# Start-up load pacing, an early square-root activation, later weight-split steps in the top-k rounds, and the residual reload split into column blocks

A Trainium2 kernel in raw Bass, reviewed for correctness before it was run.

## The reference

~~~python
import math
import jax, jax.numpy as jnp
from jax import lax
import numpy as np
D_MODEL = 2048
BATCH = 1
SEQ = 512
DEPTH = 1
RNN_WIDTH = D_MODEL // 2
RNN_BLOCKS = 16
RNN_BLOCK_DIM = RNN_WIDTH // RNN_BLOCKS
CONV_WIDTH = 4
LRU_C = 8.0
N_HEADS = 8
HEAD_DIM = 128
ATTN_WIDTH = N_HEADS * HEAD_DIM
IDX_HEADS = 16
IDX_DIM = 64
INDEX_TOPK_MAX = 256
Q_BLOCK = 64
D_FF = 4 * D_MODEL
NORM_EPS = 1e-6
SPLITS = (RNN_WIDTH, RNN_WIDTH, ATTN_WIDTH, ATTN_WIDTH, ATTN_WIDTH,
          IDX_HEADS * IDX_DIM, IDX_DIM, IDX_HEADS, D_MODEL, D_MODEL)
D_IN = sum(SPLITS)
SPLIT_OFFSETS = tuple(int(o) for o in np.cumsum(SPLITS)[:-1])
kernel_name = 'hybrid_rglru_dsa_gated_block'
def rms_norm(x, g):
    xf = x.astype(jnp.float32)
    y = xf * lax.rsqrt(jnp.mean(xf * xf, axis=-1, keepdims=True) + NORM_EPS)
    return (y * g.astype(jnp.float32)).astype(x.dtype)
def causal_depthwise_conv(x, w, b):
    S = x.shape[1]
    xp = jnp.pad(x, ((0, 0), (CONV_WIDTH - 1, 0), (0, 0)))
    y = b
    for j in range(CONV_WIDTH):
        y = y + w[j] * xp[:, j:j + S]
    return y
def block_diag_linear(x, w, b):
    B, S, C = x.shape
    xb = x.reshape(B, S, RNN_BLOCKS, RNN_BLOCK_DIM)
    y = jnp.einsum('bsnd,nde->bsne', xb, w).reshape(B, S, C)
    return y + b
def rg_lru(x, w_r, b_r, w_i, b_i, lam):
    xf = x.astype(jnp.float32)
    r = jax.nn.sigmoid(block_diag_linear(xf, w_r.astype(jnp.float32), b_r.astype(jnp.float32)))
    i = jax.nn.sigmoid(block_diag_linear(xf, w_i.astype(jnp.float32), b_i.astype(jnp.float32)))
    log_a = -LRU_C * r * jax.nn.softplus(-lam.astype(jnp.float32))
    a = jnp.exp(log_a)
    mult = jnp.sqrt(-jnp.expm1(2.0 * log_a))
    u = mult * i * xf
    def combine(left, right):
        a1, b1 = left
        a2, b2 = right
        return a1 * a2, a2 * b1 + b2
    _, h = lax.associative_scan(combine, (a, u), axis=1)
    return h.astype(x.dtype)
def dsa_sparse_attention(q, k, v, iq, ik, iw, slopes):
    B, S = q.shape[0], q.shape[1]
    n_keys = S
    topk = min(INDEX_TOPK_MAX, n_keys // 4)
    n_blocks = S // Q_BLOCK
    key_pos = jnp.arange(S, dtype=jnp.int32)
    idx_scale = IDX_DIM ** -0.5
    w_scale = IDX_HEADS ** -0.5
    attn_scale = HEAD_DIM ** -0.5
    def one_block(blk):
        start = blk * Q_BLOCK
        qb = lax.dynamic_slice_in_dim(q, start, Q_BLOCK, axis=1)
        iqb = lax.dynamic_slice_in_dim(iq, start, Q_BLOCK, axis=1)
        iwb = lax.dynamic_slice_in_dim(iw, start, Q_BLOCK, axis=1)
        q_pos = start + jnp.arange(Q_BLOCK, dtype=jnp.int32)
        logits = jnp.einsum('bqhd,bsd->bqhs', iqb, ik).astype(jnp.float32) * idx_scale
        index_score = jnp.einsum('bqhs,bqh->bqs', jax.nn.relu(logits),
                                 iwb.astype(jnp.float32) * w_scale)
        causal = key_pos[None, :] <= q_pos[:, None]
        index_score = jnp.where(causal[None], index_score, -jnp.inf)
        _, sel = lax.top_k(index_score, topk)
        k_sel = jax.vmap(lambda kk, ii: kk[ii])(k, sel)
        v_sel = jax.vmap(lambda vv, ii: vv[ii])(v, sel)
        s = jnp.einsum('bqhd,bqkhd->bhqk', qb, k_sel).astype(jnp.float32) * attn_scale
        dist = (q_pos[None, :, None] - sel).astype(jnp.float32)
        s = s - slopes[None, :, None, None] * dist[:, None]
        valid = sel <= q_pos[None, :, None]
        s = jnp.where(valid[:, None], s, -jnp.inf)
        p = jax.nn.softmax(s, axis=-1).astype(v.dtype)
        o = jnp.einsum('bhqk,bqkhd->bqhd', p, v_sel)
        return o.reshape(B, Q_BLOCK, N_HEADS * HEAD_DIM)
    out = lax.map(one_block, jnp.arange(n_blocks, dtype=jnp.int32))
    return out.transpose(1, 0, 2, 3).reshape(B, S, N_HEADS * HEAD_DIM)
def setup_inputs(seed: int = 0) -> dict:
    key = jax.random.key(seed)
    ks = jax.random.split(key, 20)
    f32 = jnp.float32
    def nrm(k, shape, fan_in):
        return jax.random.normal(k, shape, f32) * (fan_in ** -0.5)
    x = jax.random.normal(ks[0], (BATCH, SEQ, D_MODEL), f32)
    norm_mix_g = 1.0 + 0.02 * jax.random.normal(ks[1], (DEPTH, D_MODEL), f32)
    w_in = nrm(ks[2], (DEPTH, D_MODEL, D_IN), D_MODEL)
    conv_w = nrm(ks[3], (DEPTH, CONV_WIDTH, RNN_WIDTH), CONV_WIDTH)
    conv_b = 0.02 * jax.random.normal(ks[4], (DEPTH, RNN_WIDTH), f32)
    w_rg_r = nrm(ks[5], (DEPTH, RNN_BLOCKS, RNN_BLOCK_DIM, RNN_BLOCK_DIM), RNN_BLOCK_DIM)
    b_rg_r = 0.02 * jax.random.normal(ks[6], (DEPTH, RNN_WIDTH), f32)
    w_rg_i = nrm(ks[7], (DEPTH, RNN_BLOCKS, RNN_BLOCK_DIM, RNN_BLOCK_DIM), RNN_BLOCK_DIM)
    b_rg_i = 0.02 * jax.random.normal(ks[8], (DEPTH, RNN_WIDTH), f32)
    u = jax.random.uniform(ks[9], (DEPTH, RNN_WIDTH), f32, 0.9, 0.999)
    a0 = u ** (1.0 / LRU_C)
    lru_lambda = jnp.log(a0) - jnp.log1p(-a0)
    w_branch_rnn = nrm(ks[10], (DEPTH, RNN_WIDTH, D_MODEL), RNN_WIDTH)
    w_branch_attn = nrm(ks[11], (DEPTH, ATTN_WIDTH, D_MODEL), ATTN_WIDTH)
    w_out = nrm(ks[12], (DEPTH, D_MODEL, D_MODEL), D_MODEL)
    norm_mlp_g = 1.0 + 0.02 * jax.random.normal(ks[13], (DEPTH, D_MODEL), f32)
    w_mlp_up = nrm(ks[14], (DEPTH, D_MODEL, D_FF), D_MODEL)
    w_mlp_down = nrm(ks[15], (DEPTH, D_FF, D_MODEL), D_FF)
    norm_final_g = 1.0 + 0.02 * jax.random.normal(ks[16], (D_MODEL,), f32)
    return {'x': x, 'norm_mix_g': norm_mix_g, 'w_in': w_in, 'conv_w': conv_w,
            'conv_b': conv_b, 'w_rg_r': w_rg_r, 'b_rg_r': b_rg_r, 'w_rg_i': w_rg_i,
            'b_rg_i': b_rg_i, 'lru_lambda': lru_lambda, 'w_branch_rnn': w_branch_rnn,
            'w_branch_attn': w_branch_attn, 'w_out': w_out, 'norm_mlp_g': norm_mlp_g,
            'w_mlp_up': w_mlp_up, 'w_mlp_down': w_mlp_down, 'norm_final_g': norm_final_g}
def reference(x, norm_mix_g, w_in, conv_w, conv_b, w_rg_r, b_rg_r, w_rg_i, b_rg_i,
              lru_lambda, w_branch_rnn, w_branch_attn, w_out, norm_mlp_g,
              w_mlp_up, w_mlp_down, norm_final_g):
    B, S, _ = x.shape
    slopes = 2.0 ** (-8.0 * jnp.arange(1, N_HEADS + 1, dtype=jnp.float32) / N_HEADS)
    h = x
    for l in range(DEPTH):
        u = rms_norm(h, norm_mix_g[l])
        proj = u @ w_in[l]
        (rx, rgate, q, k, v, iq, ik, iw, gate_a, gate_b) = jnp.split(proj, SPLIT_OFFSETS, axis=-1)
        xc = causal_depthwise_conv(rx, conv_w[l], conv_b[l])
        ya = rg_lru(xc, w_rg_r[l], b_rg_r[l], w_rg_i[l], b_rg_i[l], lru_lambda[l]) * jax.nn.gelu(rgate)
        yb = dsa_sparse_attention(q.reshape(B, S, N_HEADS, HEAD_DIM),
                                  k.reshape(B, S, N_HEADS, HEAD_DIM),
                                  v.reshape(B, S, N_HEADS, HEAD_DIM),
                                  iq.reshape(B, S, IDX_HEADS, IDX_DIM), ik, iw, slopes)
        mixed = (jax.nn.sigmoid(gate_a) * (ya @ w_branch_rnn[l])
                 + jax.nn.sigmoid(gate_b) * (yb @ w_branch_attn[l]))
        h = h + mixed @ w_out[l]
        u = rms_norm(h, norm_mlp_g[l])
        h = h + jnp.square(jax.nn.relu(u @ w_mlp_up[l])) @ w_mlp_down[l]
    return rms_norm(h, norm_final_g)
_drawn_inputs = setup_inputs
def setup_inputs(seed=0):
    import zlib
    import numpy as np
    out = dict(_drawn_inputs(seed))
    spreads = {}
    factors = {'b_rg_r': 48.384, 'b_rg_i': 36.994, 'norm_mlp_g': 3.154, 'norm_final_g': 8.465}
    for name, (base, spread) in spreads.items():
        noise = np.random.default_rng([zlib.crc32(name.encode()), seed]).standard_normal(out[name].shape)
        drawn = base * np.exp(spread * noise) if base else spread * noise
        out[name] = __import__('jax').numpy.asarray(drawn.astype(out[name].dtype))
    for name, factor in factors.items():
        out[name] = (out[name] * factor).astype(out[name].dtype)
    return out
~~~

## The kernel before

This version passed the check below.

Parts that the change does not touch are left out, as marked.

~~~python
import numpy as np
import concourse.bass as bass
from concourse import mybir
F32 = mybir.dt.float32
F32R = mybir.dt.float32r
ACT = mybir.ActivationFunctionType
ALU = mybir.AluOpType
AX = mybir.AxisListType
P = 128
S = 512
D = 2048
RNN = D // 2
HEADS = 8
HD = 128
IDX_HEADS = 16
IDX_DIM = 64
D_FF = 4 * D
TOPK = min(256, S // 4)
LRU_C = 8.0
EPS = 1e-6
TT = S // P
KD = D // P
KR = RNN // P
PAD = 4
RXW = S + PAD
C_RX, C_RG, C_Q, C_K, C_V = 0, RNN, 2 * RNN, 3 * RNN, 4 * RNN
C_IQ = 5 * RNN
C_IK = C_IQ + IDX_HEADS * IDX_DIM
C_GA = C_IK + IDX_DIM + IDX_HEADS
C_GB = C_GA + D
IKW = IDX_DIM + IDX_HEADS
U_IQRX = 1
U_RG = U_IQRX + 16
U_GA = U_RG + 8
U_WR = U_GA + 16
U_HD = U_WR + 8
U_GB = U_HD + 24
U_WO = U_GB + 24
U_ML = U_WO + 16
MLP_GROUPS = 8
UNITS = U_ML + MLP_GROUPS * 16
B_IQRX = 1
B_RG = B_IQRX + 16
B_GA = B_RG + 8
B_WR = B_GA + 16
B_HD = B_WR + 16
B_GB = B_HD + 24
B_WO = B_GB + 32
B_ML = B_WO + 16
NEG = -3.0e38
CHUNK_W = [P * (t + 1) for t in range(TT)]
CHUNK_O = [sum(CHUNK_W[:t]) for t in range(TT)]
PACKED = sum(CHUNK_W)
PR_GMLP, PR_CW, PR_CB, PR_BR, PR_BI, PR_LAM = 0, 16, 48, 56, 64, 72
PR_ROWS = 80
LRU_DVE = ["conv0", "conv1", "conv2", "conv3", "asq", "var", "gated", "u", "scan", "y", "lo"]
LRU_ACT = ["r", "i", "a", "th", "mult", "hi"]
def lru_dve(i, step, j):
    return 2 * len(LRU_DVE) * i + 2 * LRU_DVE.index(step) + j + 1
def lru_act(i, step, j):
    return 2 * len(LRU_ACT) * i + 2 * LRU_ACT.index(step) + j + 1
class Semaphores:
    def __init__(self, nc):
        self.x_in = [nc.alloc_semaphore(f"x_in{t}") for t in range(TT)]
        self.gmix_in = nc.alloc_semaphore("gmix_in")
        self.ik_hi = nc.alloc_semaphore("ik_hi")
        self.ik_lo = nc.alloc_semaphore("ik_lo")
        self.iq_hi = nc.alloc_semaphore("iq_hi")
        self.kq_hi = nc.alloc_semaphore("kq_hi")
        self.fin_g = nc.alloc_semaphore("fin_g")
        self.fin_sum = nc.alloc_semaphore("fin_sum")
        self.par_in = nc.alloc_semaphore("par_in")
        self.g_in = nc.alloc_semaphore("g_in")
        self.ikd_in = nc.alloc_semaphore("ikd_in")
        self.bd_in = nc.alloc_semaphore("bd_in")
        self.h_in = nc.alloc_semaphore("h_in")
        self.out_st = nc.alloc_semaphore("out_st")
        self.ident_ok = nc.alloc_semaphore("ident_ok")
        self.zeros_ok = nc.alloc_semaphore("zeros_ok")
        self.mask_ok = nc.alloc_semaphore("mask_ok")
        self.par_t = nc.alloc_semaphore("par_t")
        self.par_ok = nc.alloc_semaphore("par_ok")
        self.lam_step = nc.alloc_semaphore("lam_step")
        self.x_ready = nc.alloc_semaphore("x_ready")
        self.xs_ready = nc.alloc_semaphore("xs_ready")
        self.ss_ready = nc.alloc_semaphore("ss_ready")
        self.rs_ready = nc.alloc_semaphore("rs_ready")
        self.feat_t = nc.alloc_semaphore("feat_t")
        self.feat_hi = nc.alloc_semaphore("feat_hi")
        self.feat_lo = nc.alloc_semaphore("feat_lo")
        self.hi_ready = nc.alloc_semaphore("hi_ready")
        self.lo_ready = nc.alloc_semaphore("lo_ready")
        self.quarter = nc.alloc_semaphore("quarter")
        self.drained = nc.alloc_semaphore("drained")
        self.iwt = nc.alloc_semaphore("iwt")
        self.iw_ok = nc.alloc_semaphore("iw_ok")
        self.idx_mm = nc.alloc_semaphore("idx_mm")
        self.relu_done = nc.alloc_semaphore("relu_done")
        self.acc_done = nc.alloc_semaphore("acc_done")
        self.topk_step = nc.alloc_semaphore("topk_step")
        self.sel_ok = nc.alloc_semaphore("sel_ok")
        self.lru_mm = nc.alloc_semaphore("lru_mm")
        self.lru_v = nc.alloc_semaphore("lru_v")
        self.lru_a = nc.alloc_semaphore("lru_a")
        self.scores_ready = nc.alloc_semaphore("scores_ready")
        self.biased = nc.alloc_semaphore("biased")
        self.negmax = nc.alloc_semaphore("negmax")
        self.exped = nc.alloc_semaphore("exped")
        self.recip = nc.alloc_semaphore("recip")
        self.normed = nc.alloc_semaphore("normed")
        self.p_t = nc.alloc_semaphore("p_t")
        self.pt_done = nc.alloc_semaphore("pt_done")
        self.v_t = nc.alloc_semaphore("v_t")
        self.vt_ok = nc.alloc_semaphore("vt_ok")
        self.av_ready = nc.alloc_semaphore("av_ready")
        self.yb_done = nc.alloc_semaphore("yb_done")
        self.yb_hi = nc.alloc_semaphore("yb_hi")
        self.yb_lo = nc.alloc_semaphore("yb_lo")
        self.mix_ok = nc.alloc_semaphore("mix_ok")
        self.mix_hi = nc.alloc_semaphore("mix_hi")
        self.mix_lo = nc.alloc_semaphore("mix_lo")
        self.ss2_ok = nc.alloc_semaphore("ss2_ok")
        self.rs2_ok = nc.alloc_semaphore("rs2_ok")
        self.mlp_hi = nc.alloc_semaphore("mlp_hi")
        self.mlp_sq = nc.alloc_semaphore("mlp_sq")
        self.mlp_lo = nc.alloc_semaphore("mlp_lo")
        self.fin_ss = nc.alloc_semaphore("fin_ss")
        self.fin_rs = nc.alloc_semaphore("fin_rs")
        self.fin_ok = nc.alloc_semaphore("fin_ok")
        self.raw_in = [nc.alloc_semaphore(f"raw_in{k}") for k in range(2)]
def hybrid_block(nc, x, g_mix, w_in, conv_w, conv_b, w_r, b_r, w_i, b_i, lam, w_br, w_ba, w_out,
                 g_mlp, w_up, w_down, g_fin, out):
    KB = 1024
    BASE = (nc.sbuf_base + 63) // 64 * 64
# ... lines 135 to 194 left out
    iwq = at("iwq", top + 1.375, [P, TT - 1, IDX_HEADS], F32)
    small = at("small", top + 1.5625, [P, 128], F32)
    sp_t = at("sp_t", top + 2.0625, [P, 8, 8], F32)
    slopes = at("slopes", top + 2.3125, [P, HEADS], F32)
    abias = at("abias", top - 5.0, [P, PACKED], F32)
    smneg, smsum, sminv = (small[:, 8 * k:8 * k + 8] for k in range(3))
    top8 = small[:, 24:32]
    ss1, rs1, ss2, rs2, ss3, rs3 = (small[:, 32 + 4 * k:36 + 4 * k] for k in range(6))
    sq3 = small[:, 80:96].rearrange("p (t c) -> p t c", t=TT)
    eps = small[:, 64:65]
    sp8, nsp8 = sp_t[:, 6], sp_t[:, 7]
    stream = [nc.alloc_psum_tensor(f"stream{b}", [P, S], F32) for b in range(4)]
    aux = [nc.alloc_psum_tensor(f"aux{b}", [P, S], F32) for b in range(4)]
# ... lines 208 to 211 left out
    w_br_k = w_br[0].rearrange("(k p) n -> p k n", p=P)
    w_ba_k = w_ba[0].rearrange("(k p) n -> p k n", p=P)
    w_out_k = w_out[0].rearrange("(k p) n -> p k n", p=P)
    w_up_k = w_up[0].rearrange("(k p) n -> p k n", p=P)
    w_down_k = w_down[0].rearrange("(k p) n -> p k n", p=P)
    x_t = x[0].rearrange("(t p) d -> p t d", p=P)
    out_t = out[0].rearrange("(t p) d -> p t d", p=P)
    def chunks(*tensors):
        return [t[:, k, 0:S] for t in tensors for k in range(t.shape[1])]
    u_hi, u_lo = chunks(uhi), chunks(ulo)
    ya_hi, ya_lo = chunks(yahi), chunks(yalo)
    yb_hi, yb_lo = chunks(ybhi), chunks(yblo)
    m_hi, m_lo = chunks(mhi), chunks(mlo)
    v_hi, v_lo = chunks(vhi_a, vhi_b), chunks(vlo_a, vlo_b)
    hid_hi, hid_lo = chunks(hidhi), chunks(hidlo)
    def four(t):
        return t[:].rearrange("p (k n) -> p k n", k=4)
    def eight(t):
        return t[:].rearrange("p (k n) -> p k n", k=8)
    block = nc.Block()
    block.__enter__()
    @block.sync
    def _(sp):
        def load(n, slot, dst, src):
            if not isinstance(n, int) or n >= 2:
                sp.wait_ge(s.lo_ready, n - 1)
            sp.dma_start(dst, src).then_inc(raw_in[slot], 16)
        def blocks(n, cols, src, k0=0, units=4):
            for j in range(units):
                load(n + j, (U_IQRX + j) % 2, four(raw[(U_IQRX + j) % 2]),
                     src[:, k0 + 4 * j:k0 + 4 * j + 4, cols])
        load(0, 0, raw[0][:, 0:KD * IKW].rearrange("p (k n) -> p k n", k=KD),
             w_in_k[:, :, C_IK:C_IK + IKW])
        sp.wait_ge(s.x_in[TT - 1], 16)
        for i in range(2):
            blocks(U_IQRX + 8 * i, bass.ds(C_IQ + 512 * i, 512), w_in_k)
            blocks(U_IQRX + 8 * i + 4, bass.ds(C_RX + 512 * i, 512), w_in_k)
        with sp.Fori(0, 2) as i:
            blocks(U_RG + 4 * i, bass.ds(C_RG + 512 * i, 512), w_in_k)
        with sp.Fori(0, 4) as i:
            blocks(U_GA + 4 * i, bass.ds(C_GA + 512 * i, 512), w_in_k)
        with sp.Fori(0, 4) as i:
            blocks(U_WR + 2 * i, bass.ds(512 * i, 512), w_br_k, units=2)
        with sp.Fori(0, 4) as p:
            for j, c in enumerate((C_K, C_K, C_Q, C_Q, C_V, C_V)):
                slot = (U_HD + j) % 2
                load(U_HD + 6 * p + j, slot, eight(raw[slot]),
                     w_in_k[:, 8 * (j % 2):8 * (j % 2) + 8, bass.ds(c + 256 * p, 256)])
        with sp.Fori(0, 4) as i:
            blocks(U_GB + 6 * i, bass.ds(C_GB + 512 * i, 512), w_in_k)
            blocks(U_GB + 6 * i + 4, bass.ds(256 * (2 * i), 512), w_ba_k, units=2)
        with sp.Fori(0, 4) as i:
            blocks(U_WO + 4 * i, bass.ds(512 * i, 512), w_out_k)
        with sp.Fori(0, MLP_GROUPS) as g:
            for b in range(2):
                blocks(U_ML + 16 * g + 4 * b, bass.ds(1024 * g + 512 * b, 512), w_up_k)
            for c in range(4):
                for kh in range(2):
                    j = 8 + 2 * c + kh
                    slot = (U_ML + j) % 2
                    load(U_ML + 16 * g + j, slot, four(raw[slot]),
                         w_down_k[:, bass.ds(8 * g + 4 * kh, 4), 512 * c:512 * c + 512])
        for t in range(TT):
            sp.wait_ge(s.fin_ok, 2 * t + 2)
            sp.dma_start(out_t[:, t], h[:, t]).then_inc(s.out_st, 16)
        sp.wait_ge(s.out_st, 16 * TT)
    @block.gpsimd
    def _(pool):
        pool.memset(ident[:], 0.0).then_inc(s.zeros_ok, 1)
        pool.memset(bd[:], 0.0).then_inc(s.zeros_ok, 1)
        pool.memset(eps, EPS).then_inc(s.zeros_ok, 1)
        for hh in range(HEADS):
            pool.memset(slopes[:, hh:hh + 1], 2.0 ** (-8.0 * (hh + 1) / HEADS)).then_inc(s.zeros_ok, 1)
        pool.wait_ge(s.zeros_ok, 3)
        pool.affine_select(out=ident[:], in_=ident[:], compare_op=ALU.not_equal, fill=1.0, base=0,
                           pattern=[[-1, P]], channel_multiplier=1).then_inc(s.ident_ok, 1)
        def load_bd(i):
            for j in range(2):
                for g, w in enumerate((w_r, w_i)):
                    for b in range(2):
                        pool.dma_start(bd[64 * b:64 * b + 64, j, g, 64 * b:64 * b + 64],
                                       w[0, bass.ds(4 * i + 2 * j + b, 1)].rearrange("a d e -> (a d) e")
                                       ).then_inc(s.bd_in, 16)
        load_bd(0)
        pool.wait_ge(s.feat_t, KD)
        pool.wait_ge(s.xs_ready, TT)
        pool.iota(dist[:], [[1, S]], base=0, channel_multiplier=-1,
                  allow_small_or_imprecise_dtypes=True).then_inc(s.mask_ok, 1)
        pool.memset(score[:], 0.0).then_inc(s.mask_ok, 1)
        pool.memset(rx[:, :, 0:PAD], 0.0).then_inc(s.mask_ok, 1)
        pool.wait_ge(s.mask_ok, 3)
        for t in range(1, TT):
            o = CHUNK_O[t] - P
            v = score[:, o:o + CHUNK_W[t]]
            pool.affine_select(out=v, in_=v, compare_op=ALU.is_ge, fill=NEG, base=P * t,
                               pattern=[[-1, CHUNK_W[t]]], channel_multiplier=1).then_inc(s.mask_ok, 1)
        pool.affine_select(out=abias[:, 0:P], in_=dist[:, 0:P], compare_op=ALU.is_ge, fill=NEG, base=0,
                           pattern=[[-1, P]], channel_multiplier=1).then_inc(s.mask_ok, 1)
        with pool.Fori(1, 4) as i:
            pool.wait_ge(s.lru_mm, 2 * i)
            load_bd(i)
        pool.wait_ge(s.quarter, 4 * U_WO)
        pool.wait_ge(s.mix_ok, 16)
        pool.dma_start(h[:], x_t).then_inc(s.h_in, 16)
        pool.wait_ge(s.ss2_ok, TT)
        pool.dma_start(gfin[:], g_fin.rearrange("(a d) -> a d", a=1).broadcast_to([P, D])).then_inc(s.g_in, 16)
        pool.wait_ge(s.g_in, 16)
        for c in range(3):
            for t in range(TT):
                pool.wait_ge(s.fin_ss, TT * c + t + 1)
                v = h[:, t, 512 * c:512 * c + 512]
                pool.tensor_tensor(v, v, gfin[:, 512 * c:512 * c + 512], ALU.mult).then_inc(s.fin_g, 1)
    @block.scalar
    def _(act):
        for t in range(TT):
            act.dma_start(xt[:, t], x_t[:, t]).then_inc(s.x_in[t], 16)
            if t == 0:
                act.dma_start(gmix[:], g_mix.broadcast_to([P, D])).then_inc(s.gmix_in, 16)
        for row, src, n in ((PR_GMLP, g_mlp[0], 16), (PR_CB, conv_b[0], 8),
                            (PR_BR, b_r[0], 8), (PR_BI, b_i[0], 8), (PR_LAM, lam[0], 8)):
            act.dma_start(par_rows[row:row + n, :], src.rearrange("(c p) -> c p", p=P)).then_inc(s.par_in, 16)
        act.dma_start(par_rows[PR_CW:PR_CW + 32, :],
                      conv_w[0].rearrange("j (c p) -> (j c) p", p=P)).then_inc(s.par_in, 16)
        def hi(n, slot, landed, width=2048):
            act.wait_ge(raw_in[slot], 16 * landed)
            if not isinstance(n, int) or n >= 2:
                act.wait_ge(s.quarter, 4 * n - 4)
            nc.scalar.copy(whi[slot][:, 0:width], raw[slot][:, 0:width]).then_inc(s.hi_ready, 1)
        def next_hi(base, per, i, j):
            b = base + j + 1
            hi(b + per * i, b % 2, b // 2 + 1 + (per // 2) * i)
        act.wait_ge(s.zeros_ok, 3)
        def u_hi_part(t):
            for k in range(4):
                act.wait_ge(s.feat_t, 4 * t + k + 1)
                nc.scalar.copy(uhi[:, 4 * k:4 * k + 4, P * t:P * t + P],
                               aux[k][:].rearrange("p (c n) -> p c n", c=4)).then_inc(s.feat_hi, 1)
        for t in range(TT):
            act.wait_ge(s.x_in[t], 16)
            if t:
                act.wait_ge(s.ss_ready, t)
            nc.scalar.activation(junk1[:], xt[:, t], ACT.Square, accum_out=ss1[:, t:t + 1]).then_inc(s.ss_ready, 1)
            act.wait_ge(s.ss_ready, t + 1)
            nc.scalar.activation(ss1[:, t:t + 1], ss1[:, t:t + 1], ACT.Sqrt, bias=eps, scale=1.0 / D).then_inc(s.rs_ready, 1)
            if t:
                u_hi_part(t - 1)
        hi(0, 0, 1, KD * IKW)
        u_hi_part(TT - 1)
        act.wait_ge(s.par_t, 1)
        nc.scalar.copy(par[:], bank[3][:, 0:PR_ROWS]).then_inc(s.par_ok, 1)
        act.wait_ge(s.lam_step, 2)
        nc.scalar.activation(sp_t[:, 1], sp_t[:, 0], ACT.Exp, scale=-1.0).then_inc(s.lam_step, 1)
        hi(1, 1, 1)
        act.wait_ge(s.quarter, 4)
        act.wait_ge(s.feat_lo, KD)
        nc.scalar.copy(ikw[0:IKW, :], stream[0][0:IKW, :]).then_inc(s.drained, 1)
        act.wait_ge(s.drained, 1)
        act.dma_start(ikd[IDX_DIM:2 * IDX_DIM, :], ikw[0:IDX_DIM, :]).then_inc(s.ikd_in, 16)
        nc.scalar.copy(ikhi[0:IDX_DIM, :], ikw[0:IDX_DIM, :]).then_inc(s.ik_hi, 1)
        act.wait_ge(s.iwt, 1)
        nc.scalar.activation(iwq[:], aux[0][:, 0:(TT - 1) * IKW].rearrange("p (t c) -> p t c", t=TT - 1)[:, :, IDX_DIM:IKW],
                             ACT.Copy, scale=IDX_DIM ** -0.5 * IDX_HEADS ** -0.5).then_inc(s.iw_ok, 1)
        act.wait_ge(s.ikd_in, 16)
        nc.scalar.copy(ikhi[IDX_DIM:P, :], ikd[IDX_DIM:P, :]).then_inc(s.ik_hi, 1)
# ... lines 376 to 383 left out
        with act.Fori(0, 2) as i:
            for j in range(8):
                next_hi(U_IQRX, 8, i, j)
                for q in range(4):
                    if j == 3:
                        act.wait_ge(s.quarter, 4 * (U_IQRX + 3) + q + 1 + 32 * i)
                        nc.scalar.copy(iqhi[:, q], stream[q][:]).then_inc(s.iq_hi, 1)
                    if j == 7:
                        act.wait_ge(s.quarter, 4 * (U_IQRX + 7) + q + 1 + 32 * i)
                        nc.scalar.copy(rx[:, bass.ds(4 * i + q, 1), PAD:RXW].rearrange("p a n -> p (a n)"), stream[q][:]).then_inc(s.drained, 1)
                    if j >= 4 and q < 3:
                        relu_step(i, 3 * (j - 4) + q)
        with act.Fori(0, 2) as i:
            for j in range(4):
                next_hi(U_RG, 4, i, j)
            for q in range(4):
                act.wait_ge(s.quarter, 4 * (U_RG + 3) + q + 1 + 16 * i)
                nc.scalar.activation(rg[:, bass.ds(4 * i + q, 1)].rearrange("p a n -> p (a n)"), stream[q][:], ACT.Gelu_apprx_tanh).then_inc(s.drained, 1)
        act.wait_ge(s.lam_step, 23)
        act.wait_ge(s.sel_ok, 3)
        with act.Fori(0, 4) as i:
# ... lines 405 to 417 left out
            for j in range(2):
                act.wait_ge(s.lru_v, lru_dve(i, "var", j))
                nc.scalar.activation(lru["rr"][:, j], lru["th"][:, j], ACT.Sqrt).then_inc(s.lru_a, 1)
            for j in range(2):
                act.wait_ge(s.lru_v, lru_dve(i, "y", j))
                nc.scalar.copy(yahi[:, bass.ds(2 * i + j, 1), 0:S].rearrange("p a n -> p (a n)"), lru["xc"][:, j]).then_inc(s.lru_a, 1)
            next_hi(U_GA, 4, i, 3)
            for q in range(4):
                act.wait_ge(s.quarter, 4 * (U_GA + 3) + q + 1 + 16 * i)
                nc.scalar.activation(mix[:, bass.ds(4 * i + q, 1)].rearrange("p a n -> p (a n)"), stream[q][:], ACT.Sigmoid).then_inc(s.drained, 1)
        with act.Fori(0, 4) as i:
# ... lines 429 to 449 left out
        def head_hi(p, j, dst, scale):
            for m in range(2):
                act.wait_ge(s.quarter, 4 * (U_HD + j) + 2 * m + 2 + 24 * p)
                nc.scalar.activation(dst[:, m], stream[m][:], ACT.Copy, scale=scale).then_inc(s.kq_hi, 1)
        def heads(p, lag):
# ... lines 455 to 475 left out
        def gate_b(i, first, last):
# ... lines 477 to 491 left out
            for q in range(4):
                act.wait_ge(s.quarter, 4 * (U_GB + 3) + q + 1 + 24 * i)
                nc.scalar.activation(gb[:, q], stream[q][:], ACT.Sigmoid).then_inc(s.drained, 1)
            next_hi(U_GB, 6, i, 4)
# ... lines 496 to 512 left out
        with act.Fori(0, 3) as i:
            for j in range(4):
                next_hi(U_WO, 4, i, j)
        next_hi(U_WO, 4, 3, 0)
        v_hi_part(0)
        next_hi(U_WO, 4, 3, 1)
        v_hi_part(4)
        next_hi(U_WO, 4, 3, 2)
        next_hi(U_WO, 4, 3, 3)
        act.wait_ge(s.quarter, 4 * U_ML)
        v_hi_part(8)
        def mlp(g, first, last):
            for b in range(2):
# ... lines 526 to 536 left out
                for q in range(4):
                    act.wait_ge(s.quarter, 4 * (U_ML + 4 * b + 3) + q + 1 + 64 * g)
                    nc.scalar.activation(relu_h[:, q], stream[q][:], ACT.Relu).then_inc(s.drained, 1)
                for q in range(4):
                    act.wait_ge(s.mlp_sq, 8 * g + 4 * b + q + 1)
                    nc.scalar.copy(hidhi[:, 4 * b + q], sq_h[:, q]).then_inc(s.mlp_hi, 1)
            for c in range(4):
# ... lines 544 to 547 left out
                if last:
                    for t in range(TT):
# ... lines 550 to 554 left out
                        if c == 3:
                            act.wait_ge(s.fin_sum, t + 1)
                            nc.scalar.activation(ss3[:, t:t + 1], ss3[:, t:t + 1], ACT.Sqrt, bias=eps,
                                                 scale=1.0 / D).then_inc(s.fin_rs, 1)
        mlp(0, True, False)
# ... lines 560 to 563 left out
    def _(dve):
        V = nc.vector
        def lo(n, slot, width=2048):
            dve.wait_ge(s.hi_ready, n + 1)
            V.tensor_tensor(wlo[slot][:, 0:width], raw[slot][:, 0:width], whi[slot][:, 0:width].bitcast(F32),
                            ALU.subtract).then_inc(s.lo_ready, 1)
        def next_lo(base, per, i, j):
            b = base + j + 1
            lo(b + per * i, b % 2)
        def u_lo_part(t):
            for k in range(4):
# ... lines 575 to 579 left out
        for t in range(TT):
# ... lines 581 to 586 left out
            if t:
                u_lo_part(t - 1)
        lo(0, 0, KD * IKW)
        u_lo_part(TT - 1)
        dve.wait_ge(s.par_ok, 1)
# ... lines 592 to 598 left out
        lam_op(V.tensor_tensor(sp_t[:, 0], sp_t[:, 0], la, ALU.max))
        lo(1, 1)
        n_lam[0] += 1
        dve.wait_ge(s.lam_step, 3)
# ... lines 603 to 621 left out
        dve.sem_inc(s.acc_done, 4)
        dve.wait_ge(s.mask_ok, 7)
        dve.wait_ge(s.iw_ok, 1)
        def acc_step(i, st):
            t = 1 + st % 3
            o, n = CHUNK_O[t] - P, CHUNK_W[t]
            for hh in range(2):
                b = 2 * (st % 2) + hh
                col = bass.ds(8 * i + 2 * (st // 3) + hh, 1)
                dve.wait_ge(s.acc_done, 24 * i + 2 * st + hh + 4)
                dve.wait_ge(s.relu_done, 24 * i + 2 * st + hh + 5)
                V.scalar_tensor_tensor(out=score[:, o:o + n], in0=rbuf[:, b, 0:n], scalar=iwq[:, t - 1, col],
                                       in1=score[:, o:o + n], op0=ALU.mult, op1=ALU.add).then_inc(s.acc_done, 1)
        with dve.Fori(0, 2) as i:
            for j in range(8):
                next_lo(U_IQRX, 8, i, j)
                if j == 3:
                    for q in range(4):
                        dve.wait_ge(s.iq_hi, 4 * i + q + 1)
                        V.tensor_tensor(iqlo[:, q], stream[q][:], iqhi[:, q].bitcast(F32),
                                        ALU.subtract).then_inc(s.drained, 1)
                if j >= 4:
                    for q in range(3):
                        acc_step(i, 3 * (j - 4) + q)
        step = [0]
        def tk(ins):
            step[0] += 1
            ins.then_inc(s.topk_step, 1)
        dve.wait_ge(s.acc_done, 52)
        tk(V.tensor_copy(work[:], score[:]))
        for r in range(TOPK // 8):
            if r % 2 == 0:
                n = U_RG + r // 2 + 1
                lo(n, n % 2)
            for t in range(1, TT):
                o, n = CHUNK_O[t] - P, CHUNK_W[t]
                dve.wait_ge(s.topk_step, step[0])
                tk(V.max(top8, work[:, o:o + n]))
                dve.wait_ge(s.topk_step, step[0])
                tk(V.match_replace(work[:, o:o + n], top8, work[:, o:o + n], NEG))
        for t in range(1, TT):
            o, n = CHUNK_O[t] - P, CHUNK_W[t]
            dve.wait_ge(s.topk_step, step[0])
            tk(V.tensor_tensor(work[:, o:o + n], score[:, o:o + n], work[:, o:o + n], ALU.is_gt))
            dve.wait_ge(s.topk_step, step[0])
            tk(V.tensor_scalar(work[:, o:o + n], work[:, o:o + n], -1.0, -NEG, ALU.add, ALU.mult))
            dve.wait_ge(s.topk_step, step[0])
            V.scalar_tensor_tensor(out=abias[:, o + P:o + P + n], in0=dist[:, 0:n], scalar=-float(P * t),
                                   in1=work[:, o:o + n], op0=ALU.add, op1=ALU.add).then_inc(s.sel_ok, 1)
        xc, rr, ii, aa, th = (lru[n] for n in ("xc", "rr", "ii", "aa", "th"))
        def one(t, i, j, a=0, b=S):
            return t[:, bass.ds(2 * i + j, 1), a:b].rearrange("p a n -> p (a n)")
        with dve.Fori(0, 4) as i:
            next_lo(U_GA, 4, i, 0)
            for j in range(2):
                V.tensor_scalar(xc[:, j], one(rx, i, j, PAD - 3, RXW - 3), par[:, bass.ds(PR_CW + 2 * i + j, 1)],
                                par[:, bass.ds(PR_CB + 2 * i + j, 1)], ALU.mult, ALU.add).then_inc(s.lru_v, 1)
            for k in range(1, 4):
                for j in range(2):
                    dve.wait_ge(s.lru_v, lru_dve(i, f"conv{k - 1}", j))
                    V.scalar_tensor_tensor(out=xc[:, j], in0=one(rx, i, j, PAD - 3 + k, RXW - 3 + k),
                                           scalar=par[:, bass.ds(PR_CW + 8 * k + 2 * i + j, 1)], in1=xc[:, j],
                                           op0=ALU.mult, op1=ALU.add).then_inc(s.lru_v, 1)
            next_lo(U_GA, 4, i, 1)
            for j in range(2):
                dve.wait_ge(s.lru_a, lru_act(i, "th", j))
                V.tensor_tensor(rr[:, j], aa[:, j], aa[:, j], ALU.mult).then_inc(s.lru_v, 1)
            for j in range(2):
                dve.wait_ge(s.lru_v, lru_dve(i, "asq", j))
                V.scalar_tensor_tensor(out=th[:, j], in0=rr[:, j], scalar=1.0, in1=th[:, j],
                                       op0=ALU.add, op1=ALU.mult).then_inc(s.lru_v, 1)
            next_lo(U_GA, 4, i, 2)
# ... lines 694 to 705 left out
            for j in range(2):
                dve.wait_ge(s.lru_a, lru_act(i, "hi", j))
                V.tensor_tensor(one(yalo, i, j), xc[:, j], one(yahi, i, j).bitcast(F32), ALU.subtract).then_inc(s.lru_v, 1)
            dve.wait_ge(s.lru_v, lru_dve(i, "lo", 1))
            next_lo(U_GA, 4, i, 3)
        with dve.Fori(0, 4) as i:
            next_lo(U_WR, 2, i, 0)
            next_lo(U_WR, 2, i, 1)
            for q in range(4):
                m = mix[:, bass.ds(4 * i + q, 1)].rearrange("p a n -> p (a n)")
                dve.wait_ge(s.quarter, 4 * (U_WR + 1) + q + 1 + 8 * i)
                V.tensor_tensor(m, stream[q][:], m, ALU.mult).then_inc(s.drained, 1)
        place = [(3, 384), (4, 0), (3, 0), (2, 0)]
# ... lines 719 to 745 left out
        with dve.Fori(0, 4) as p:
# ... lines 747 to 758 left out
            for m in range(2):
                dve.wait_ge(s.quarter, 4 * (U_HD + 5) + 2 * m + 2 + 24 * p)
                V.tensor_copy(vf[:, m], stream[m][:]).then_inc(s.drained, 1)
        def gate_b(i, first, last):
# ... lines 763 to 767 left out
                    dve.wait_ge(s.yb_hi, c + 1)
                    V.tensor_tensor(yblo[:, c], yb[:, c], ybhi[:, c].bitcast(F32), ALU.subtract).then_inc(s.yb_lo, 1)
            next_lo(U_GB, 6, i, 3)
            next_lo(U_GB, 6, i, 4)
            if last:
                for c in range(KD - 4):
                    dve.wait_ge(s.mix_hi, c + 1)
                    V.tensor_tensor(mlo[:, c], mix[:, c], mhi[:, c].bitcast(F32), ALU.subtract).then_inc(s.mix_lo, 1)
            next_lo(U_GB, 6, i, 5)
            for q in range(4):
                m = mix[:, 4 * i + q] if isinstance(i, int) else \
                    mix[:, bass.ds(4 * i + q, 1)].rearrange("p a n -> p (a n)")
                if q >= 2:
                    dve.wait_ge(s.mix_ok, 4 * i + q - 1)
                dve.wait_ge(s.quarter, 4 * (U_GB + 5) + q + 1 + 24 * i)
                V.tensor_tensor(ga_tmp[:, q % 2], stream[q][:], gb[:, q], ALU.mult).then_inc(s.drained, 1)
                dve.wait_ge(s.drained, B_GB + 4 + q + 1 + 8 * i)
                V.tensor_tensor(m, m, ga_tmp[:, q % 2], ALU.add).then_inc(s.mix_ok, 1)
        gate_b(0, True, False)
        with dve.Fori(1, 3) as i:
            gate_b(i, False, False)
        gate_b(3, False, True)
        for c in range(KD - 4, KD):
            dve.wait_ge(s.mix_hi, c + 1)
            V.tensor_tensor(mlo[:, c], mix[:, c], mhi[:, c].bitcast(F32), ALU.subtract).then_inc(s.mix_lo, 1)
        def v_lo_part(c0):
            for c in range(c0, c0 + 4):
                dve.wait_ge(s.feat_hi, KD + c + 1)
                V.scalar_tensor_tensor(out=v_lo[c], in0=aux[c % 4][:], scalar=par[:, PR_GMLP + c:PR_GMLP + c + 1],
                                       in1=v_hi[c].bitcast(F32), op0=ALU.mult, op1=ALU.subtract).then_inc(s.feat_lo, 1)
        def out_sums(i):
            for t in range(TT):
                v = h[:, t, bass.ds(512 * i, 512)]
                dve.wait_ge(s.quarter, 4 * (U_WO + 3) + t + 1 + 16 * i)
                V.tensor_tensor(v, stream[t][:], v, ALU.add).then_inc(s.drained, 1)
        dve.wait_ge(s.h_in, 16)
        with dve.Fori(0, 3) as i:
            for j in range(4):
                next_lo(U_WO, 4, i, j)
            out_sums(i)
        next_lo(U_WO, 4, 3, 0)
        v_lo_part(0)
        next_lo(U_WO, 4, 3, 1)
        v_lo_part(4)
        next_lo(U_WO, 4, 3, 2)
        next_lo(U_WO, 4, 3, 3)
        out_sums(3)
        v_lo_part(8)
        def mlp(g, first, last):
            for b in range(2):
                for j in range(4):
                    next_lo(U_ML, 16, g, 4 * b + j)
                    if first and b == 0 and j == 0:
                        v_lo_part(12)
                for q in range(4):
                    dve.wait_ge(s.drained, B_ML + 4 * b + q + 1 + 24 * g)
                    V.tensor_tensor(sq_h[:, q], relu_h[:, q], relu_h[:, q], ALU.mult).then_inc(s.mlp_sq, 1)
                for q in range(4):
                    dve.wait_ge(s.mlp_hi, 8 * g + 4 * b + q + 1)
                    V.tensor_tensor(hidlo[:, 4 * b + q], sq_h[:, q], hidhi[:, 4 * b + q].bitcast(F32),
                                    ALU.subtract).then_inc(s.mlp_lo, 1)
            if first:
                dve.wait_ge(s.ss2_ok, TT)
                V.tensor_scalar(ss2, ss2, 1.0 / D, EPS, ALU.mult, ALU.add).then_inc(s.rs2_ok, 1)
                dve.wait_ge(s.rs2_ok, 1)
                V.reciprocal(rs2, ss2).then_inc(s.rs2_ok, 1)
                dve.wait_ge(s.rs2_ok, 2)
            for c in range(4):
# ... lines 836 to 839 left out
                for t in range(TT):
                    v = h[:, t, 512 * c:512 * c + 512]
                    dve.wait_ge(s.quarter, 4 * (U_ML + 9 + 2 * c) + t + 1 + 64 * g)
                    V.scalar_tensor_tensor(out=v, in0=stream[t][:], scalar=rs2[:, t:t + 1], in1=v,
                                           op0=ALU.mult, op1=ALU.add).then_inc(s.drained, 1)
# ... lines 845 to 863 left out
    def _(pe):
        T = nc.tensor
        PE_ONLY = [pe.engine]
# ... lines 867 to 877 left out
        def feature_unit(n, slot, hi_t, lo_t, k0, first, last, free):
            pe.wait_ge(s.lo_ready, n + 1)
            wh, wl = four(whi[slot]), four(wlo[slot])
            for m in range(4):
# ... lines 882 to 884 left out
                products(stream[m][:], [(wh[:, k, c], wl[:, k, c], hi_t[k0 + k], lo_t[k0 + k])
                                        for k in range(4)], first, last).then_inc(s.quarter, 1)
                yield m
        def token_unit(n, slot, hi_t, lo_t, k0, first, last, free):
            pe.wait_ge(s.lo_ready, n + 1)
            wh, wl = four(whi[slot]), four(wlo[slot])
            for t in range(TT):
# ... lines 892 to 894 left out
                products(stream[t][:], [(hi_t[k0 + k][:, c], lo_t[k0 + k][:, c], wh[:, k], wl[:, k])
                                        for k in range(4)], first, last).then_inc(s.quarter, 1)
        def feature_block(base, i, per, off, units, hi_t, lo_t, free, after=()):
            for j in range(units):
# ... lines 899 to 924 left out
        for q in range(4):
            products(stream[0][0:IKW, :], [(wh[:, k], wl[:, k], u_hi[k], u_lo[k]) for k in range(4 * q, 4 * q + 4)],
                     q == 0, q == 3).then_inc(s.quarter, 1)
        pe.wait_ge(s.drained, 1)
        for t in range(1, TT):
# ... lines 930 to 953 left out
        with loop(0, 2) as i:
            feature_block(U_RG, i, 4, 0, 4, u_hi, u_lo, all_four(B_RG + 4 * i))
        with loop(0, 4) as i:
            def lru_gates():
# ... lines 958 to 963 left out
            feature_block(U_GA, i, 4, 0, 4, u_hi, u_lo, all_four(B_GA + 4 * i), [lru_gates])
        pe.wait_ge(s.lru_v, lru_dve(1, "lo", 1))
        with loop(0, 4) as i:
            feature_block(U_WR, i, 2, 0, 2, ya_hi, ya_lo, all_four(B_WR + 4 * i),
                          [lambda: pe.wait_ge(s.lru_v, lru_dve(3, "lo", 1))])
        def pair_unit(n, slot, half, free):
            pe.wait_ge(s.lo_ready, n + 1)
            wh, wl = eight(whi[slot]), eight(wlo[slot])
            for m in range(2):
# ... lines 973 to 975 left out
                for k0 in (0, 4):
                    products(stream[m][:], [(wh[:, k, c], wl[:, k, c], u_hi[8 * half + k], u_lo[8 * half + k])
                                            for k in range(k0, k0 + 4)],
                             half == 0 and k0 == 0, half == 1 and k0 == 4).then_inc(s.quarter, 1)
        place = [(3, 384), (4, 0), (3, 0), (2, 0)]
        def head_scores(p):
# ... lines 982 to 1059 left out
        def project(i, after):
            for j in range(4):
                pe.wait_ge(s.mix_lo, 4 * j + 4)
                token_unit(U_WO + 4 * i + j, (U_WO + j) % 2, m_hi, m_lo, 4 * j, j == 0, j == 3, B_WO - 4 + 4 * i)
                if j < len(after):
                    after[j]()
# ... lines 1066 to 1091 left out
INPUTS = ["x", "norm_mix_g", "w_in", "conv_w", "conv_b", "w_rg_r", "b_rg_r", "w_rg_i", "b_rg_i", "lru_lambda",
          "w_branch_rnn", "w_branch_attn", "w_out", "norm_mlp_g", "w_mlp_up", "w_mlp_down", "norm_final_g"]
def kernel(**inputs):
# ... lines 1095 to 1098 left out
    for name in INPUTS:
        a = np.ascontiguousarray(inputs[name])
        arrays[f"in_{name}"] = a
        args.append(nc.dram_tensor(f"in_{name}", a.shape, F32, kind="ExternalInput").ap())
    args.append(nc.dram_tensor("out", (1, S, D), F32, kind="ExternalOutput").ap())
# ... lines 1104 to 1106 left out
~~~

## The change

The change trims stalls at several points of the block. The first weight load is held until the second x tile is in, and a small Sqrt runs early so that its activation table is already resident when the norm needs it. In the top-k rounds each weight remainder is computed after its pair of rounds instead of before it. The reload of x into `h` becomes four 512-column DMAs paced by the output projection, and each residual add waits only for its own columns.

~~~diff
--- before.py
+++ after.py
@@ -83,8 +83,9 @@
         self.lam_step = nc.alloc_semaphore("lam_step")
         self.x_ready = nc.alloc_semaphore("x_ready")
         self.xs_ready = nc.alloc_semaphore("xs_ready")
         self.ss_ready = nc.alloc_semaphore("ss_ready")
+        self.root_table = nc.alloc_semaphore("root_table")
         self.rs_ready = nc.alloc_semaphore("rs_ready")
         self.feat_t = nc.alloc_semaphore("feat_t")
         self.feat_hi = nc.alloc_semaphore("feat_hi")
         self.feat_lo = nc.alloc_semaphore("feat_lo")
@@ -239,8 +240,9 @@
         def blocks(n, cols, src, k0=0, units=4):
             for j in range(units):
                 load(n + j, (U_IQRX + j) % 2, four(raw[(U_IQRX + j) % 2]),
                      src[:, k0 + 4 * j:k0 + 4 * j + 4, cols])
+        sp.wait_ge(s.x_in[1], 16)
         load(0, 0, raw[0][:, 0:KD * IKW].rearrange("p (k n) -> p k n", k=KD),
              w_in_k[:, :, C_IK:C_IK + IKW])
         sp.wait_ge(s.x_in[TT - 1], 16)
         for i in range(2):
@@ -309,11 +311,12 @@
                            pattern=[[-1, P]], channel_multiplier=1).then_inc(s.mask_ok, 1)
         with pool.Fori(1, 4) as i:
             pool.wait_ge(s.lru_mm, 2 * i)
             load_bd(i)
-        pool.wait_ge(s.quarter, 4 * U_WO)
         pool.wait_ge(s.mix_ok, 16)
-        pool.dma_start(h[:], x_t).then_inc(s.h_in, 16)
+        for i in range(4):
+            pool.wait_ge(s.quarter, 4 * U_WO + 16 * i)
+            pool.dma_start(h[:, :, 512 * i:512 * i + 512], x_t[:, :, 512 * i:512 * i + 512]).then_inc(s.h_in, 16)
         pool.wait_ge(s.ss2_ok, TT)
         pool.dma_start(gfin[:], g_fin.rearrange("(a d) -> a d", a=1).broadcast_to([P, D])).then_inc(s.g_in, 16)
         pool.wait_ge(s.g_in, 16)
         for c in range(3):
@@ -340,8 +343,9 @@
         def next_hi(base, per, i, j):
             b = base + j + 1
             hi(b + per * i, b % 2, b // 2 + 1 + (per // 2) * i)
         act.wait_ge(s.zeros_ok, 3)
+        nc.scalar.activation(small[:, 96:97], eps, ACT.Sqrt).then_inc(s.root_table, 1)
         def u_hi_part(t):
             for k in range(4):
                 act.wait_ge(s.feat_t, 4 * t + k + 1)
                 nc.scalar.copy(uhi[:, 4 * k:4 * k + 4, P * t:P * t + P],
@@ -649,17 +653,17 @@
             ins.then_inc(s.topk_step, 1)
         dve.wait_ge(s.acc_done, 52)
         tk(V.tensor_copy(work[:], score[:]))
         for r in range(TOPK // 8):
-            if r % 2 == 0:
-                n = U_RG + r // 2 + 1
-                lo(n, n % 2)
             for t in range(1, TT):
                 o, n = CHUNK_O[t] - P, CHUNK_W[t]
                 dve.wait_ge(s.topk_step, step[0])
                 tk(V.max(top8, work[:, o:o + n]))
                 dve.wait_ge(s.topk_step, step[0])
                 tk(V.match_replace(work[:, o:o + n], top8, work[:, o:o + n], NEG))
+            if r % 2 == 1:
+                n = U_RG + r // 2 + 1
+                lo(n, n % 2)
         for t in range(1, TT):
             o, n = CHUNK_O[t] - P, CHUNK_W[t]
             dve.wait_ge(s.topk_step, step[0])
             tk(V.tensor_tensor(work[:, o:o + n], score[:, o:o + n], work[:, o:o + n], ALU.is_gt))
@@ -795,13 +799,13 @@
                 dve.wait_ge(s.feat_hi, KD + c + 1)
                 V.scalar_tensor_tensor(out=v_lo[c], in0=aux[c % 4][:], scalar=par[:, PR_GMLP + c:PR_GMLP + c + 1],
                                        in1=v_hi[c].bitcast(F32), op0=ALU.mult, op1=ALU.subtract).then_inc(s.feat_lo, 1)
         def out_sums(i):
+            dve.wait_ge(s.h_in, 16 * i + 16)
             for t in range(TT):
                 v = h[:, t, bass.ds(512 * i, 512)]
                 dve.wait_ge(s.quarter, 4 * (U_WO + 3) + t + 1 + 16 * i)
                 V.tensor_tensor(v, stream[t][:], v, ALU.add).then_inc(s.drained, 1)
-        dve.wait_ge(s.h_in, 16)
         with dve.Fori(0, 3) as i:
             for j in range(4):
                 next_lo(U_WO, 4, i, j)
             out_sums(i)
~~~

## The check

The check is the build for the chip, then a run in the instruction-level simulator with its race detector on. The run must end, and the outputs must be finite and agree with the reference within bounds. The ways it can end:

A. it passes
B. a data race: two accesses to the same memory (SBUF, PSUM or DRAM) that nothing orders, a PSUM bank conflict among them
C. a semaphore race: a wait that different increments can meet, or an increment or clear that is not ordered with a wait and can change what the wait sees
D. deadlock or hang: instructions wait on each other for ever, whether the build finds the cycle, the simulator stops, or the run times out
E. NaN or inf turns up in an output or on the way
F. wrong values: finite, but they differ from the reference by more than the check allows
G. a read of memory that was never written or still holds another tile's data, or an access out of bounds
H. the build refuses the kernel: no space, an operand or instruction that the hardware rules do not allow, or a check of the builder such as low-precision accumulation
I. the chip stops the program with an error

## The review, before the run

**Residual reload, `h` and `h_in` (highest risk).** Pool now issues four DMAs, each with `.then_inc(s.h_in, 16)`. DMA i is gated by `pool.wait_ge(s.quarter, 4 * U_WO + 16 * i)`. DVE waits `dve.wait_ge(s.h_in, 16 * i + 16)` in `out_sums(i)`, so the thresholds are 16, 32, 48 and 64. The totals match, and the column slices match those of `out_sums`.

The question is whether DMA i has completed before DMA i+1 can add to the same semaphore. U_WO is 97, so DMA 0 is issued at quarter 388 and DMA 1 at quarter 404. Quarter 404 means that PE has finished output block 0.
- Block 0 needs `lo_ready` through unit U_WO+3, `mix_lo`, and streams drained by the gate phase (`B_WO - 4 + 4 * i` with i = 0). None of these depends on `h_in`.
- The old `dve.wait_ge(s.h_in, 16)` stood before the loop, ahead of `next_lo(U_WO, 4, i, j)`. The new wait comes after all four `next_lo` calls of the block.
- PE can therefore finish block 0, and Pool can issue DMA 1, with DMA 0 unfinished and DVE not yet past its wait for 16.

The same holds for DMAs 1 and 2 at threshold 32, and for DMAs 2 and 3 at 48. DMAs two apart are ordered, because block i+1 needs the drains of `out_sums(i)`, but only in that DMA i+2 is issued after DVE's wait for `16 * i + 16`. Only the wait for 64 covers every increment.

Issuing both from Pool's queue does not order their completions. The Trainium skill's "DMA: Bandwidth & Descriptors" says a DMA's 16 increments come from engines that finish independently, and that two DMAs in flight on one semaphore can together meet a threshold meant for the first. In practice block 0 is far longer than a 1 MiB load, so the values would probably be right. A detector that works from ordering would still object.

The other DMA semaphores follow a stricter rule. `x_in` has one per tile and `raw_in` one per slot. A `raw_in` slot is reloaded only after `lo_ready`, which follows the ACT wait on the earlier load. `out_st` is waited on only at its total.

**Other hazards on `h`.** DMA 0 keeps both old gates, `mix_ok` 16 and quarter 4·U_WO, and the later pieces start later still. Reuse of the bytes beneath `h` is therefore no less protected. DMA i+1 and `out_sums(i)` touch disjoint columns.

**Deadlock around `h`.** DMA i needs block i−1, which needs `out_sums(i-2)`, which needs DMA i−2. There is no cycle.

**Top-k rounds.** TOPK is 128, so there are 16 rounds. Odd r gives n = U_RG+1 to U_RG+8, the same eight units in the same order. `lo` waits for `hi_ready` n+1, and `hi` waits for quarter 4n−4, so slot reuse is still ordered. The top-k steps keep their `topk_step` waits and need nothing from these units, so no cycle appears.

**Early Sqrt.** It reads `eps` after `act.wait_ge(s.zeros_ok, 3)` and writes `small[:, 96:97]`. `sq3` ends at column 96 and `small` has 128 columns, so no other visible view covers that column. `root_table` is never waited on, which is harmless. The input is 1e-6, so the result is finite.

**First load gate.** `sp.wait_ge(s.x_in[1], 16)` depends on an ACT DMA issued before any ACT wait. It only delays `load(0, ...)`.

**Shapes and numerics.** The DMA slices on both sides are [128, 4, 512] in F32. The arithmetic is unchanged. A register expression in a wait is already used elsewhere, for example on `acc_done`.

The place that deserves the least trust is the shared `h_in` count with partial thresholds.

A 25%, B 6%, C 62%, D 2%, E 0.5%, F 1.5%, G 1%, H 1.5%, I 0.5%.

Forecast: C

## The result

The version failed with a semaphore race.

~~~text
SemaphoreRace: Pool (I-664) increments semaphore 115:h_in from 16 to 32 and is not ordered after DVE (I-3725)'s wait for it >= 16, which can be met by Pool (I-662) (incremented it to 16) and also by this update: on hardware the wait may pass after either.
~~~

## The repair

A later version passed the same check. Against the failing version:

~~~diff
--- before.py
+++ after.py
@@ -306,21 +306,23 @@
             o = CHUNK_O[t] - P
             v = score[:, o:o + CHUNK_W[t]]
             pool.affine_select(out=v, in_=v, compare_op=ALU.is_ge, fill=NEG, base=P * t,
                                pattern=[[-1, CHUNK_W[t]]], channel_multiplier=1).then_inc(s.mask_ok, 1)
         pool.affine_select(out=abias[:, 0:P], in_=dist[:, 0:P], compare_op=ALU.is_ge, fill=NEG, base=0,
                            pattern=[[-1, P]], channel_multiplier=1).then_inc(s.mask_ok, 1)
         with pool.Fori(1, 4) as i:
             pool.wait_ge(s.lru_mm, 2 * i)
             load_bd(i)
+        pool.wait_ge(s.quarter, 4 * U_WO)
         pool.wait_ge(s.mix_ok, 16)
         for i in range(4):
-            pool.wait_ge(s.quarter, 4 * U_WO + 16 * i)
+            if i:
+                pool.wait_ge(s.drained, B_WO + 4 * i)
             pool.dma_start(h[:, :, 512 * i:512 * i + 512], x_t[:, :, 512 * i:512 * i + 512]).then_inc(s.h_in, 16)
         pool.wait_ge(s.ss2_ok, TT)
         pool.dma_start(gfin[:], g_fin.rearrange("(a d) -> a d", a=1).broadcast_to([P, D])).then_inc(s.g_in, 16)
         pool.wait_ge(s.g_in, 16)
         for c in range(3):
             for t in range(TT):
                 pool.wait_ge(s.fin_ss, TT * c + t + 1)
                 v = h[:, t, 512 * c:512 * c + 512]
                 pool.tensor_tensor(v, v, gfin[:, 512 * c:512 * c + 512], ALU.mult).then_inc(s.fin_g, 1)
~~~

## Why

**The fault.** The change splits one reload of `h` into four DMAs that all count on `h_in`. It lets DVE wait for a partial count while the next increment can already be on its way.

On Pool, the four trips run:
- `pool.wait_ge(s.quarter, 4 * U_WO + 16 * i)`
- the DMA, with `.then_inc(s.h_in, 16)`

On DVE, `out_sums(i)` begins with `dve.wait_ge(s.h_in, 16 * i + 16)`.

U_WO is 97, so trip 0 of Pool is gated at quarter 388 and trip 1 at quarter 404. Quarter 404 says only that PE has finished output block 0, which uses units 97 to 100. PE needs `lo_ready` for those units. DVE supplies unit 97 in the gate phase. It supplies 98, 99 and 100 in the first three `next_lo(U_WO, 4, i, j)` calls of trip 0. All of these stand before `out_sums(0)` in DVE's order. PE can therefore reach 404, and Pool can issue the second DMA, before DVE has passed its wait for 16.

Only trip 0 of DVE waits for 16, so the message's `>= 16` wait is that one. The increment "from 16 to 32" is the second of the four DMAs. Either it or the first can meet the wait, and nothing orders it after the wait. That is the report.

The place of the wait matters too. The old `dve.wait_ge(s.h_in, 16)` stood ahead of the loop, and so ahead of `next_lo`. Had the first wait stayed there, units 98 to 100 would have been released only after it, and quarter 404 would have implied that it had passed. The quarter gate and the moved wait make the fault together.

**The repair.** The deciding lines are:
- `if i:`
- `pool.wait_ge(s.drained, B_WO + 4 * i)`

B_WO is 113, so trips 1, 2 and 3 wait for 117, 121 and 125. Each `out_sums` adds four to `drained`, and 117 is reached only when `out_sums(0)` has finished its four adds. Those adds follow the wait for 16 in DVE's order. So the second DMA cannot be issued before that wait has passed, and the same holds for 32 and 48. The threshold 64 has no later increment.

This is a cure. Each threshold can be met only by the full completion of the DMAs it names, because the next DMA does not yet exist. There is no cycle: DMA i needs `out_sums(i-1)`, which needs DMA i−1. The price is that DMA i starts after the adds of the block before it, and no longer alongside them.

The new gate also implies the old one. The last add of `out_sums(i-1)` waits for quarter 4·97 + 16·i.

`pool.wait_ge(s.quarter, 4 * U_WO)` before `mix_ok` only keeps the gate of trip 0, which the loop no longer carries. It has no part in curing the race.

The Sqrt with `root_table`, the wait on `x_in[1]` and the later `lo` in the top-k rounds are left unchanged by the repair, and that version passed. They have nothing to do with the fault.

**Not settled.** The run reports one pair only. The pairs at 32 and 48 follow from the same reasoning but were not reported. One semaphore per DMA, or the wait for each trip placed ahead of that trip's `next_lo` calls, should also work (not run).

## On a chip

Harm is possible on a chip. "DMA: Bandwidth & Descriptors" in the Trainium skill says that a DMA's engines each add one as their own share lands, and that two DMAs in flight on one semaphore can together fill a threshold meant for the first; DVE would then add into stale columns of `h`, and late data could overwrite the sum. It needs part of the first DMA to be still unfinished after PE has run a whole output block, and nothing shown measures how likely that is.

## The review in hindsight

The review was right in the letter and in the place. The deciding step was to ask whether DMA i has completed "before DMA i+1 can add to the same semaphore", by following what quarter 404 proves. It stated that block 0 depends on `lo_ready`, `mix_lo` and earlier drains, that "None of these depends on `h_in`", and that the new wait comes "after all four `next_lo` calls of the block". Comparing this with the old position of the wait showed why the order had been lost.

It also noted that "DMAs two apart are ordered, because block i+1 needs the drains of `out_sums(i)`". Those drains are counted on `drained`, the very count by which the repair orders neighbouring DMAs.

One sentence was weaker than the rest: "In practice block 0 is far longer than a 1 MiB load". The size is correct, since [128, 4, 512] F32 is 1 MiB, but the block's length was never worked out. The forecast did not rest on it.

## What to carry to other kernels

When one DMA is split into several that count on one semaphore, check for every partial threshold that the next DMA is issued only after the waiter has passed that threshold, or after its issuer has itself waited for the DMAs counted so far to complete. A gate on a third engine's progress proves this only if that progress itself depends on such a wait. Otherwise gate the next DMA on something the waiter does after its wait, as the repair does with `drained`, and check that no other increments can bring that count to the gate without it. Moving a wait later in its engine's order can remove such an ordering even when all counts still match.
